# A change to a kernel

A Trainium2 kernel in raw Bass. Each change is traced through the code before it is run; then its result is given, and at the end why.

## The inputs

From the reference program:

~~~python
D_MODEL = 1024
BATCH = 1
SEQ = 128
DEPTH = 2
DEC_BATCH = 1
DEC_SEQ = 512
PAST_LEN = 128
GRID_W = 64
BLOCK = 128
A_HEADS = 8
A_KV_HEADS = 2
A_HEAD_DIM = 64
WINDOW = 128
B_HEADS = 4
B_DK = 128
B_DV = 128
CHUNK = 64
SHORT_CONV = 3
C_HEADS = 8
C_Q_LORA = 384
C_KV_LORA = 256
C_NOPE = 128
C_ROPE = 64
C_V = 128
D_FF = 2816
FFN_CONV = 3
ROPE_BASE = 10000.0
EPS = 1e-6
N_MOD = 6
A_Q = A_HEADS * A_HEAD_DIM
A_KV = A_KV_HEADS * A_HEAD_DIM
B_QK = B_HEADS * B_DK
B_VW = B_HEADS * B_DV
B_CONV_CH = 2 * B_QK + B_VW
EVEN_IN = A_Q + 2 * A_KV + B_CONV_CH + B_VW + 4 * B_HEADS
EVEN_OUT = A_Q + B_VW
ODD_IN = C_Q_LORA + C_KV_LORA + C_ROPE
kernel_name = "hybrid_diffusion_prefix_trunk_step"
~~~

The reference program's inputs, by name, type and shape:

~~~text
x_prompt: float32 [1, 128, 1024]
x_sample: float32 [1, 512, 1024]
cache_attn_k: float32 [1, 1, 128, 2, 64]
cache_attn_v: float32 [1, 1, 128, 2, 64]
state_delta_fwd: float32 [1, 1, 4, 128, 128]
state_delta_bwd: float32 [1, 1, 4, 128, 128]
cache_mla_ckv: float32 [1, 1, 128, 256]
cache_mla_kpe: float32 [1, 1, 128, 64]
c: float32 [1, 1024]
c_ctx: float32 [1024]
w_mod: float32 [2, 1024, 6144]
b_mod: float32 [2, 6144]
norm_pre: float32 [2, 2, 1024]
norm_post: float32 [2, 2, 1024]
ffn_w_up: float32 [2, 1024, 5632]
ffn_conv: float32 [2, 3, 5632]
ffn_w_down: float32 [2, 2816, 1024]
ev_w_in: float32 [1, 1024, 2832]
ev_conv: float32 [1, 3, 1536]
ev_a_log: float32 [1, 2, 4]
ev_dt_bias: float32 [1, 2, 4]
ev_sink: float32 [1, 8]
ev_out_norm: float32 [1, 128]
ev_w_out: float32 [1, 1024, 1024]
od_w_in: float32 [1, 1024, 704]
od_q_norm: float32 [1, 384]
od_kv_norm: float32 [1, 256]
od_w_q_up: float32 [1, 384, 1536]
od_w_kv_up: float32 [1, 256, 2048]
od_w_out: float32 [1, 1024, 1024]
~~~

## The kernel

This version passes the check below. Parts that the changes do not touch are left out, as marked.

~~~python
from contextlib import ExitStack
import numpy as np
import concourse.bass as bass
from concourse import mybir
ALU = mybir.AluOpType
ACT = mybir.ActivationFunctionType
AX_X = mybir.AxisListType.X
F32 = mybir.dt.float32
F32R = mybir.dt.float32r
P = 128
D = 1024
KD = D // P
PROMPT, SAMPLE, PAST = 128, 512, 128
P0, S0 = 1, 130
TW = 644
HW = TW // 2
# ... lines 17 to 23 left out
C_HEADS, C_Q, C_KV, C_NOPE, C_ROPE, C_V = 8, 384, 256, 128, 64, 128
D_FF = 2816
FCH = D_FF // P
FH = FCH // 2
# ... lines 28 to 74 left out
def build(nc, a, outs):
# ... lines 76 to 85 left out
    def S(name):
        if name not in sems:
            sems[name] = stack.enter_context(nc.semaphore(name))
        return sems[name]
# ... lines 90 to 94 left out
        before = NORMS[:[name for name, _, _ in NORMS].index(tag)]
# ... lines 96 to 115 left out
    def place(name, shape, off, dt=F32):
        return nc.alloc_sbuf_tensor_at(name, [P] + shape, dt, offset=BASE + 4 * off)
    R_X = region(KD * TW)
    R_H = region(2 * KD * TW)
    R_G = region(2 * al(FH * TW))
    R_F = region(KD * TW)
# ... lines 122 to 129 left out
    R_T = region(6 * al(TW))
    assert BASE + 4 * at[0] <= nc.sbuf_usable_end, (BASE + 4 * at[0], nc.sbuf_usable_end)
    X = place("x_t", [KD, TW], R_X)
    Hh = place("h_hi", [KD, TW], R_H, F32R)
    Hl = place("h_lo", [KD, TW], R_H + KD * TW, F32R)
    Gh = place("g_hi", [FH, TW], R_G, F32R)
    Gl = place("g_lo", [FH, TW], R_G + al(FH * TW), F32R)
    F = place("f_t", [KD, TW], R_F)
# ... lines 138 to 140 left out
    CT = place("consts", [N_CONST, P], R_CONST)
    VC = place("vec_cols", [512], R_VC)
    MOD = [place(f"mod{l}", [96], R_MOD + 96 * l) for l in range(2)]
    PA = [[place(f"pre_gain{l}{i}", [16], R_MOD + 192 + 16 * (2 * l + i)) for i in range(2)] for l in range(2)]
    PG = [[place(f"post_gain{l}{i}", [16], R_MOD + 256 + 16 * (2 * l + i)) for i in range(2)] for l in range(2)]
    EPSC = place("eps", [8], R_EPS)
    def tslot(name, i, shape=None):
        return place(name, shape or [TW], R_T + i * al(TW))
    SQ = [tslot("sq0", 0), tslot("sq1", 1)]
    ACC = tslot("sq_sum", 2)
    RST = tslot("rstd", 3)
    TN = [tslot("scaled0", 4), tslot("scaled1", 5)]
    U = [tslot("u0", 0), tslot("u1", 1)]
    Y = [tslot("conv0", 2), tslot("conv1", 3)]
    SILU_A = tslot("silu_a", 4)
# ... lines 156 to 161 stand in the diff
    SCR = place("silu_r", [16], R_SC + 32)
    QA = place("qa_ka_va", [6, TW], R_G)
    QKV = place("qkv_b", [12, TW], R_G + 6 * TW)
    SG = place("silu_gate", [4, TW], R_G + 18 * TW)
    AB = tslot("ab_rows", 4)
    KTOK = place("k_tok", [NT, 4, P], R_F)
    VTOK = place("v_tok", [NT, 4, P], R_F + NT * 4 * P)
    gate_at = [R_T + 5 * al(TW)]
    def gate(name, n):
        o = gate_at[0]
        gate_at[0] += al(n)
        assert gate_at[0] <= R_T + 6 * al(TW)
        return place(name, [n], o)
    ABC = gate("ab_cols", NT * 16)
    ZG = gate("gate_z", NT * 8)
# ... lines 177 to 184 left out
    EAL = gate("neg_exp_a_log", 8)
    ELC = [gate(f"tile_decay{c}", 4) for c in range(2)]
    def hslot(name, i, dt=F32):
        return place(name, [4, P], R_H + 512 * i, dt)
    DA = [hslot(f"d_a{c}", 9 * c + 0) for c in range(2)]
    DQ = [hslot(f"d_qk{c}", 9 * c + 1) for c in range(2)]
    QG = [hslot(f"q_decay{c}", 9 * c + 2) for c in range(2)]
    BS = [[hslot(f"level_b{c}{x}", 9 * c + (3, 7)[x]) for x in range(2)] for c in range(2)]
    VB = [hslot(f"v_beta{c}", 9 * c + 3) for c in range(2)]
    KBE = [hslot(f"k_beta_decay{c}", 9 * c + 7) for c in range(2)]
    ZS = [hslot(f"level_z{c}", 9 * c + 4) for c in range(2)]
    TS = [hslot(f"t_inv{c}", 9 * c + 5) for c in range(2)]
    UU = [hslot(f"u_tok{c}", 9 * c + 5) for c in range(2)]
    RS = [hslot(f"r_inv{c}", 9 * c + 6) for c in range(2)]
    WT = [hslot(f"w_t{c}", 9 * c + 6) for c in range(2)]
# ... lines 200 to 206 stand in the diff
    ASM = place("attn_small", [256], R_T + 3072)
    OA = [place(f"o_attn{s}", [512], R_F + 512 * s) for s in range(2)]
    KW = PAST + TW
    AKT = [place(f"k_attn{g}", [KW], R_F + 1024 + g * al(KW)) for g in range(2)]
    AV = place("v_attn_tok", [NT + 1, P], R_F + 1024 + 2 * al(KW))
    AKC = place("k_ctx_rows", [P], R_F + 1024 + 2 * al(KW) + (NT + 1) * P)
    AKO = place("k_out_rows", [P], R_F + 1024 + 2 * al(KW) + (NT + 2) * P)
    SNK = place("sink_b", [8], R_F + 1024 + 2 * al(KW) + (NT + 3) * P)
    SNK8 = place("sink_scaled", [8], R_F + 1024 + 2 * al(KW) + (NT + 3) * P + 8)
    g = [R_G]
    def gslot(name, shape, dt=F32):
        o = g[0]
        g[0] += al(int(np.prod(shape)))
        assert g[0] <= R_G + 2 * al(FH * TW) + KD * TW
        return place(name, shape, o, dt)
    CQ = gslot("cq", [3, TW])
    CKV = gslot("ckv", [2, KW])
    CQh = gslot("cq_hi", [3, TW], F32R)
    CQl = gslot("cq_lo", [3, TW], F32R)
# ... lines 226 to 229 left out
    QPE = [gslot(f"q_rope{s}", [TW]) for s in range(2)]
    QN = [gslot(f"q_nope{s}", [TW]) for s in range(2)]
# ... lines 232 to 235 left out
    CP = [place(f"c_probs{s}", [640], R_T + 640 * s) for s in range(2)]
    CPT = [place(f"c_probs_t{s}", [640], R_T + 1280 + 640 * s) for s in range(2)]
    CSM = place("c_small", [256], R_T + 2560)
    ROT = place("rotated", [512], R_T + 2816)
    PS = stack.enter_context(nc.psum_tensor("ps", [P, 8 * 512], F32))
    def bank(b, n=512, p=P):
        return PS[0:p, b * 512:b * 512 + n]
    def pair(b, n=HW, p=P):
        return PS[0:p, b * 512:(b + 2) * 512].rearrange("p (h c) -> p h c", c=512)[:, :, 0:n]
# ... lines 245 to 284 left out
    def compact(b, s, h=None):
        ap = bank(b, 256) if h is None else PS[:, b * 512 + 64 * h:b * 512 + 64 * h + 64]
# ... lines 287 to 291 left out
    def row(m, j):
        return m[:, j, :] if isinstance(j, int) else m[:, bass.ds(j, 1), :].rearrange("p o c -> p (o c)")
    def vcol(base, j):
        return VC[:, base + j:base + j + 1] if isinstance(j, int) else VC[:, bass.ds(j + base, 1)]
# ... lines 296 to 301 left out
    def att_copy_a(act, u):
        t, h = ALLU[u]
        c0, c1 = att_local(t)
# ... lines 305 to 307 left out
        act.activation(PT[u % 2][:, c0:c1], PS[:, 1024 + 512 * (u % 2) + c0:1024 + 512 * (u % 2) + c1], ACT.Copy
                       ).then_inc(S("a_pt"), 1)
    CSC, CTP, COUT = 4 * 512, 6 * 512, PS[:, 7 * 512 + 256:7 * 512 + 384]
# ... lines 311 to 314 left out
    with stack:
        block = stack.enter_context(nc.Block())
        @block.sync
        def _(sp):
            def raw_free(n):
                if not isinstance(n, int) or n >= 2:
                    sp.wait_ge(w_lo, n - 1)
            def load(n, src, slot=None, k=None):
# ... lines 323 to 325 left out
                sp.dma_start(RAW[slot][:, 0:k, 0:src.shape[-1]], src).then_inc(w_landed[slot], 16)
            def load_two(n, srcs):
                raw_free(n)
                for r in range(2):
                    sp.dma_start(RAW[n % 2][:, 0:BL[n][1], 64 * r:64 * r + 64], srcs[r]).then_inc(w_landed[n % 2], 16)
            def rows(dst, r0, src):
                sp.dma_start(dst[r0:r0 + src.shape[0], :], src).then_inc(S("vec_landed"), 16)
            consts = a["consts"].rearrange("p (c n) -> p c n", n=P)
            sp.dma_start(CT[:, 0:C_LEVEL, :], consts[:, 0:C_LEVEL, :]).then_inc(S("consts_landed"), 16)
            rows(VR[0], V_C, a["c_ctx"].rearrange("(k p) -> k p", p=P))
            rows(VR[0], V_C + 8, a["c"].rearrange("b (k p) -> (b k) p", p=P))
            rows(VR[0], V_PRE, a["norm_pre"].rearrange("l i (k p) -> (l i k) p", p=P))
            rows(VR[0], V_POST, a["norm_post"].rearrange("l i (k p) -> (l i k) p", p=P))
            rows(VR[0], V_ECONV, a["ev_conv"].rearrange("j t (k p) -> (j t k) p", p=P))
            rows(VR[0], V_QN, a["od_q_norm"].rearrange("j (k p) -> (j k) p", p=P))
            rows(VR[0], V_KVN, a["od_kv_norm"].rearrange("j (k p) -> (j k) p", p=P))
            rows(VR[0], V_ON, a["ev_out_norm"])
            fc = a["ffn_conv"].rearrange("l t (m p) -> (l t m) p", p=P)
            rows(VR[1], 0, fc[0:128, :])
            rows(VR[2], 0, fc[128:256, :])
            rows(VR[3], 0, fc[256:264, :])
            rows(VR[3], 8, a["b_mod"].rearrange("l (m p) -> (l m) p", p=P))
            for t in range(NT):
                src = a["x_prompt"][0] if t == 0 else a["x_sample"][0, (t - 1) * P:t * P, :]
                sp.dma_start(XR[t][:, :], src).then_inc(S("x_landed"), 16)
            wm = [a["w_mod"][l].rearrange("(k p) m -> p k m", p=P) for l in range(2)]
            for part in range(2):
# ... lines 353 to 359 stand in the diff
                load(c, ein_v[:, :, c * P:(c + 1) * P])
            load(22, ein_v[:, :, 22 * P:22 * P + 16])
            sp.dma_start(CT[:, C_LEVEL:, :], consts[:, C_LEVEL:, :]).then_inc(S("consts_landed"), 16)
            for m in range(2):
                load(N0_EVEN_OUT + m, eout_v[:, :, m * P:(m + 1) * P])
            sp.wait_ge(proj_done, N0_EVEN_IN + 23)
            for c, name in enumerate(("state_delta_fwd", "state_delta_bwd")):
                sp.dma_start(ST[c][:, :, :], a[name][0, 0].rearrange("h k v -> k h v")).then_inc(S("side_landed"), 16)
            sp.wait_ge(S("l2_done"), 8)
            for dst, name in ((DTB, "ev_dt_bias"), (EAL, "ev_a_log")):
                src = a[name][0].rearrange("(o d) h -> o (d h)", o=1).broadcast_to([P, 8])
                sp.dma_start(dst[:, :], src).then_inc(S("side_landed"), 16)
            for c, dst in enumerate((new_fwd, new_bwd)):
                sp.wait_ge(*both("state_done", c, NT))
                sp.dma_start(dst[0, 0].rearrange("h k v -> k h v"), ST[c][:, :, :]).then_inc(S("out_written"), 16)
            for c in range(2):
                sp.wait_ge(*both("o_done", c, NT))
            sp.dma_start(AKC[:, :], a["cache_attn_k"][0, 0].rearrange("t g d -> t (g d)")).then_inc(S("side_landed"), 16)
            sp.dma_start(AV[:, NT, :], a["cache_attn_v"][0, 0].rearrange("t g d -> t (g d)")).then_inc(S("side_landed"), 16)
            sp.dma_start(SNK[:, :], a["ev_sink"].broadcast_to([P, 8])).then_inc(S("side_landed"), 16)
            sp.wait_ge(S("k_out_rows"), 1)
# ... lines 381 to 397 stand in the diff
            def ffn_loads(l):
                for half in range(2):
                    n0, j0 = N0_FFN[l] + half * (2 * FH + KD), half * FH
                    with sp.Fori(0, FH) as j:
                        for b in range(2):
                            load(n0 + b + 2 * j, up_v[l][:, :, bass.ds(j * P + (b * D_FF + j0 * P), P)],
                                 slot=(n0 + b) % 2, k=KD)
                    n1 = n0 + 2 * FH
                    with sp.Fori(0, KD // 2) as i:
                        for b in range(2):
                            load(n1 + b + 2 * i, down_v[l][:, j0:j0 + FH, bass.ds(i * 2 * P + b * P, P)],
                                 slot=(n1 + b) % 2, k=FH)
            ffn_loads(0)
            for c in range(2):
                load(N0_ODD_IN + c, oin_v[:, :, c * P:(c + 1) * P])
            sp.wait_ge(*of("x", "post01", 2 * KD))
            sp.dma_start(CROW[:, :, :], a["cache_mla_ckv"][0, 0].rearrange("t (k c) -> t k c", c=P)).then_inc(S("side_landed"), 16)
            for r in range(2):
                sp.dma_start(KROW[:, 64 * r:64 * r + 64], a["cache_mla_kpe"][0, 0]).then_inc(S("side_landed"), 16)
# ... lines 417 to 419 left out
            for h in range(C_HEADS):
                nr, nq, nk, nv = odd_blocks(h)
                c0 = h * (C_NOPE + C_ROPE)
                if h % 2 == 0:
                    c1 = c0 + C_NOPE
                    load_two(nr, [qup_v[:, :, c:c + 64] for c in (c1, c1 + C_NOPE + C_ROPE)])
                load(nq, qup_v[:, :, c0:c0 + P])
                load(nk, kvup_v[:, :, 2 * P * h:2 * P * h + P])
                load(nv, kvup_v[:, :, 2 * P * h + P:2 * P * h + 2 * P])
                if h == 0:
                    sp.wait_ge(S("c_out_rows"), 2)
                    sp.dma_start(new_ckv[0, 0].rearrange("t (k c) -> t k c", c=P), CROW[:, :, :]).then_inc(S("out_written"), 16)
                    sp.dma_start(new_kpe[0, 0], KROW[:, 0:64]).then_inc(S("out_written"), 16)
# ... lines 433 to 435 left out
            for t in range(NT):
                sp.wait_ge(S("y_rows_a"), t + 1)
                sp.wait_ge(S("y_rows_v"), t + 1)
                dst = y_prompt[0] if t == 0 else y_sample[0, (t - 1) * P:t * P, :]
                sp.dma_start(dst, XR[t][:, :]).then_inc(S("out_written"), 16)
            sp.wait_ge(S("out_written"), 16 * (2 + 2 + 2 + NT))
        @block.gpsimd
        def _(pool):
            def lo(n, slot=None, k=None):
                slot = n % 2 if slot is None else slot
                k = BL[n][1] if k is None else k
                pool.wait_ge(w_hi, n + 1)
                pool.tensor_tensor(WL[slot][:, 0:k, :], RAW[slot][:, 0:k, :], WH[slot][:, 0:k, :].bitcast(F32),
                                   ALU.subtract).then_inc(w_lo, 1)
            def zero_gaps(sem, *matrices):
                for x in matrices:
                    pool.memset(x[:, :, 0:1], 0.0)
                    pool.memset(x[:, :, P0 + PROMPT:S0], 0.0)
                    last = pool.memset(x[:, :, S0 + SAMPLE:TW], 0.0)
# ... lines 455 to 461 stand in the diff
            for n in range(N0_EVEN_IN, N0_EVEN_IN + 23):
                lo(n + 2)
                if n == 2:
                    pool.wait_ge(S("x_turned"), 2 * NT)
                    pool.memset(QKV[:, :, 0:1], 0.0)
                    pool.memset(QKV[:, :, TW - 1:TW], 0.0).then_inc(S("qkv_edges"), 1)
            pool.wait_ge(S("kv_turned"), 2 * NT)
            zero_gaps(S("od_gaps"), OD[:, :, :])
            pool.wait_ge(S("consts_landed"), 32)
            for r in range(NT):
                def level(lv):
                    for c in range(2):
                        if lv == 0:
                            pool.wait_ge(*both("a_ready", c, r + 1))
                            if r > 0:
# ... lines 477 to 511 left out
            def ffn(l):
                pool.wait_ge(proj_done, N0_FFN[l])
                zero_gaps(S(f"gap_zeroed{l}"), *H2)
                for x in (Gh, Gl):
                    x = x[:, :, :].bitcast(F32)
                    pool.memset(x[:, :, 0:1], 0.0)
                    last = pool.memset(x[:, :, TW - 1:TW], 0.0)
                last.then_inc(S(f"g_edges{l}"), 1)
                for half in range(2):
                    n0 = N0_FFN[l] + half * (2 * FH + KD)
                    c0 = FH * (2 * l + half)
                    def body(j, ks):
                        for b in range(2):
                            lo(n0 + 2 + b + 2 * j, slot=(n0 + b) % 2, k=ks)
                        pool.wait_ge(S("g_hi_written"), c0 + 1 + j)
# ... lines 527 to 543 left out
        def _(act):
# ... lines 545 to 551 left out
            def squares(tag, src, ready, count):
                for k in range(count):
# ... lines 554 to 556 left out
                    act.activation(SQ[k % 2][:, 0:TW], src(k), ACT.Square).then_inc(S("norm_sq"), 1)
# ... lines 558 to 563 left out
            def pre_norm(tag, l, i, ready):
                squares(tag, lambda k: X[:, k, :], ready, KD)
                rstd(tag, D)
                for k in range(KD):
                    for q, c0, c1 in CONDS:
                        act.wait_ge(*of("scaled", tag, 2 * k + q + 1))
                        col = 2 * (3 * i * 8 + k) + q
                        act.activation(Hh[:, k, c0:c1], TN[k % 2][:, c0:c1], ACT.Identity,
                                       bias=MOD[l][:, col:col + 1]).then_inc(S("norm_hh"), 1)
            def post_norm(tag, n0):
                squares(tag, lambda k: F[:, k, :], lambda k: act.wait_ge(*evacuated(n0 + k)), KD)
                rstd(tag, D)
# ... lines 576 to 578 left out
            for t in range(NT):
                act.wait_ge(S("x_turned"), 2 * t + 1)
                act.activation(X[:, 0:4, TILES[t]:TILES[t] + P], bank(6).rearrange("p (k c) -> p k c", c=P),
# ... lines 582 to 637 left out
            for t in range(NT):
                act.wait_ge(S("kv_turned"), 2 * t + 1)
                act.activation(KTOK[:, t, :, :], bank(4 + 2 * (t % 2)).rearrange("p (h c) -> p h c", c=P), ACT.Copy
# ... lines 641 to 646 left out
            for r in range(NT):
                for c in range(2):
# ... lines 649 to 652 left out
                    act.activation(QG[c][:, :, :], q4(bank(4 * c + 2)), ACT.Exp).then_inc(S("eg"), 1)
                    act.wait_ge(*both("d_abs", c, r + 1))
                    act.activation(DQ[c][:, :, :], DQ[c][:, :, :], ACT.Exp, scale=-1.0).then_inc(S("d_exp"), 1)
                for lv in range(1, LEVELS):
                    for c in range(2):
                        act.wait_ge(*both("z_done", c, LEVELS * r + lv + 1))
                        act.activation(ZS[c][:, :, :], q4(bank(4 * c)), ACT.Copy).then_inc(S("z_written"), 1)
# ... lines 660 to 665 left out
                if r < NT - 1:
                    for c in range(2):
                        act.wait_ge(*both("uw_done", c, r + 1))
                        act.activation(UU[c][:, :, :], q4(bank(4 * c + 2)), ACT.Copy).then_inc(S("u_written"), 1)
# ... lines 670 to 690 left out
            for t in range(NT):
                act.wait_ge(S("va_turned"), t + 1)
                act.activation(AV[:, t, :], bank(6 + t % 2, P), ACT.Copy).then_inc(S("v_rows"), 1)
            def att_out(i, sem):
                t = ATT[i]
                act.wait_ge(S("oa_turned"), i + 1)
                act.activation(Hh[:, 0:4, TILES[t]:TILES[t] + P], q4(bank(6)), ACT.Copy).then_inc(S(sem), 1)
            for u, (t, h) in enumerate(ALLU):
                s = u % 2
                c0, c1 = att_local(t)
# ... lines 701 to 703 left out
                act.activation(PR[s][:, c0:c1], SM[s][:, c0:c1], ACT.Exp, bias=ASM[:, 64 + u:65 + u],
# ... lines 705 to 720 left out
            def ffn(l):
                for half in range(2):
                    n0 = N0_FFN[l] + half * (2 * FH + KD)
                    c0 = FH * (2 * l + half)
                    v0 = V_FCONV + (3 * l + 1) * 2 * FCH + half * FH
                    def body(j, ks):
                        c = c0 + j
# ... lines 728 to 763 left out
            act.activation(CKV[:, :, 0:PAST], bank(6, 256).rearrange("p (k c) -> p k c", c=P), ACT.Copy).then_inc(S("c_ctx"), 1)
            act.activation(KPT[:, 0:PAST], PS[:, 6 * 512 + 256:6 * 512 + 384], ACT.Copy).then_inc(S("c_ctx"), 1)
# ... lines 766 to 784 left out
            def head_evac(h):
# ... lines 786 to 788 left out
                todo = [(nq, halves(QN[h % 2][:, :]), pair(2 * (nq % 2))),
                        (nk, halves(KN[h % 2][:, :]), pair(2 * (nk % 2), KW // 2)),
                        (nv, VO[h % 2][:, :, :].rearrange("p t c -> p (t c)"), PS[:, 1024 * (nv % 2):1024 * (nv % 2) + 768])]
# ... lines 792 to 797 left out
            def odd_turned_copy(u):
# ... lines 799 to 803 left out
                if t != 0:
                    act.activation(CPT[s][:, 512:640], PS[:, CTP + 512:CTP + 640], ACT.Copy).then_inc(S("c_pt7"), 1)
                w = P if t == 0 else 512
                act.activation(CPT[s][:, 0:w], PS[:, CTP:CTP + w], ACT.Copy).then_inc(S("c_pt"), 1)
            head_evac(0)
            for u, (h, t) in enumerate(ODDU):
# ... lines 810 to 816 left out
                act.activation(CP[s][:, 0:w], PS[:, CSC:CSC + w], ACT.Exp, bias=CSM[:, 64 + u:65 + u],
# ... lines 818 to 831 left out
            for t in range(NT):
                act.wait_ge(S("y_turned"), 2 * t + 1)
                act.activation(XR[t][:, 0:512], bank(6), ACT.Copy).then_inc(S("y_rows_a"), 1)
        @block.vector
        def _(dve):
# ... lines 837 to 841 left out
            def sums(tag, count):
                for k in range(count):
# ... lines 844 to 849 left out
            def pre_norm(tag, l, i):
                sums(tag, KD)
                dve.wait_ge(*of("rstd", tag, 1))
                def lo(k):
                    for q, c0, c1 in CONDS:
                        col = 2 * (3 * i * 8 + k) + q
                        dve.wait_ge(*of("hh", tag, 2 * k + q + 1))
                        dve.scalar_tensor_tensor(Hl[:, k, c0:c1], TN[k % 2][:, c0:c1], MOD[l][:, col:col + 1],
                                                 Hh[:, k, c0:c1].bitcast(F32), ALU.add, ALU.subtract
                                                 ).then_inc(S("norm_hl"), 1)
                for k in range(KD):
                    for q, c0, c1 in CONDS:
                        if k >= 2:
                            dve.wait_ge(*of("hl", tag, 2 * (k - 2) + q + 1))
                        dve.scalar_tensor_tensor(TN[k % 2][:, c0:c1], X[:, k, c0:c1], PA[l][i][:, 2 * k + q:2 * k + q + 1],
                                                 RST[:, c0:c1], ALU.mult, ALU.mult).then_inc(S("norm_scaled"), 1)
# ... lines 866 to 868 left out
            def post_norm(tag, l, i):
                sums(tag, KD)
                dve.wait_ge(*of("rstd", tag, 1))
                for k in range(KD + 1):
                    if k < KD:
                        for q, c0, c1 in CONDS:
                            if k >= 2:
                                dve.wait_ge(*of("x", tag, 2 * (k - 2) + q + 1))
                            dve.scalar_tensor_tensor(TN[k % 2][:, c0:c1], F[:, k, c0:c1],
                                                     PG[l][i][:, 2 * k + q:2 * k + q + 1], RST[:, c0:c1],
                                                     ALU.mult, ALU.mult).then_inc(S("norm_delta"), 1)
                    if k >= 1:
                        for q, c0, c1 in CONDS:
                            dve.wait_ge(*of("delta", tag, 2 * (k - 1) + q + 1))
                            dve.tensor_tensor(X[:, k - 1, c0:c1], X[:, k - 1, c0:c1], TN[(k - 1) % 2][:, c0:c1], ALU.add
                                              ).then_inc(S("norm_x"), 1)
            def mod_columns(l, m0, m1, b, c0):
                step(dve.tensor_tensor(MOD[l][:, 2 * m0:2 * m1].rearrange("p (m q) -> p m q", q=2),
                                       PS[:, b * 512 + c0:b * 512 + c0 + 2 * (m1 - m0)].rearrange("p (m q) -> p m q", q=2),
                                       VC[:, V_BMOD + 48 * l + m0:V_BMOD + 48 * l + m1].unsqueeze(2).broadcast_to([P, m1 - m0, 2]),
                                       ALU.add))
            def gains(l, i, part, signal="dve_step"):
                dst, vec, op = ((PA, V_PRE, ALU.add), (PG, V_POST, ALU.mult))[part - 1]
                m0 = 2 * 8 * (3 * i + part)
                v0 = vec + (2 * l + i) * 8
                step(dve.scalar_tensor_tensor(
                    dst[l][i][:, :].rearrange("p (k q) -> p k q", q=2),
                    MOD[l][:, m0:m0 + 16].rearrange("p (k q) -> p k q", q=2), 1.0,
                    VC[:, v0:v0 + 8].unsqueeze(2).broadcast_to([P, 8, 2]), op, ALU.mult), signal)
            dve.memset(X[:, :, 0:1], 0.0)
            dve.memset(X[:, :, P0 + PROMPT:S0], 0.0)
            dve.memset(X[:, :, S0 + SAMPLE:TW], 0.0)
            dve.wait_ge(S("vec_turned"), 4)
            dve.tensor_copy(VC[:, 0:122], bank(4, 122)).then_inc(S("vec_cols"), 1)
            dve.tensor_copy(VC[:, 128:488], PS[:, 4 * 512 + 128:4 * 512 + 488]).then_inc(S("vec_cols"), 1)
            dve.wait_ge(S("exp_c"), 1)
            step(dve.tensor_scalar(SCR[:, :], SCE[:, :], 1.0, None, ALU.add))
            step(dve.reciprocal(SCR[:, :], SCR[:, :]))
            dve.tensor_tensor(SCX[:, :], SCR[:, :], VC[:, 0:16], ALU.mult).then_inc(S("silu_c"), 1)
            for t in range(NT):
# ... lines 909 to 915 stand in the diff
            for c in range(12):
                y, u = Y[c % 2], U[c % 2]
                dve.wait_ge(S("e_u"), c + 1)
                dve.wait_ge(*evacuated(6 + c))
                dve.scalar_tensor_tensor(y[:, 1:643], u[:, 0:642], VC[:, V_ECONV + c:V_ECONV + c + 1], y[:, 1:643],
                                         ALU.mult, ALU.add).then_inc(S("e_conv"), 1)
                dve.wait_ge(S("e_conv"), 2 * c + 1)
                dve.scalar_tensor_tensor(y[:, 1:643], u[:, 2:644], VC[:, V_ECONV + 24 + c:V_ECONV + 25 + c], y[:, 1:643],
                                         ALU.mult, ALU.add).then_inc(S("e_conv"), 1)
            for c in range(8):
                dve.wait_ge(*of("rstd", "l2", c + 1))
                dve.scalar_tensor_tensor(QKV[:, c, 1:643], QKV[:, c, 1:643], P ** -0.5 if c < 4 else 1.0,
                                         [ACC, RST][c % 2][:, 1:643], ALU.mult, ALU.mult).then_inc(S("l2_done"), 1)
            dve.wait_ge(S("ab_turned"), NT)
            step(dve.tensor_copy(ABC[:, :], bank(6, NT * 16)))
# ... lines 931 to 943 left out
            for t in range(NT):
                dve.wait_ge(S("kv_turned"), 2 * t + 2)
                dve.tensor_copy(VTOK[:, t, :, :], q4(bank(5 + 2 * (t % 2)))).then_inc(S("v_tok"), 1)
            dve.wait_ge(S("decay_cols"), 1)
            for d in range(2):
                dve.tensor_copy(gates(GC)[:, :, d, :], PS[:, 20 * d:20 * d + 20].rearrange("p (t h) -> p t h", h=4))
            step(dve.tensor_copy(GT[:, :], PS[:, 40:80]))
# ... lines 951 to 954 left out
            for r in range(NT):
                n0, t0 = LEVELS * r, (LEVELS - 1) * r
                for c in range(2):
# ... lines 958 to 961 left out
                    dve.tensor_tensor(DQ[c][:, :, :], q4(bank(4 * c + 2)), per_head(GC, g0), ALU.subtract).then_inc(S("d_args"), 1)
                for c in range(2):
# ... lines 964 to 968 left out
                    for h in range(4):
                        last = dve.scalar_tensor_tensor(DA[c][:, h, :], PS[:, 4 * c * 512 + P * h:4 * c * 512 + P * h + P],
                                                        BETA[:, g0 + h:g0 + h + 1], DQ[c][:, h, :], ALU.mult, ALU.mult)
                    last.then_inc(S("a_ready"), 1)
                for c in range(2):
# ... lines 974 to 976 left out
                    dve.tensor_tensor(RS[c][:, :, :], q4(bank(4 * c)), ident4, ALU.add).then_inc(S("r_written"), 1)
                for lv in range(1, LEVELS):
# ... lines 979 to 988 left out
                    if lv == 1:
                        for c in range(2):
# ... lines 991 to 993 left out
                            dve.tensor_tensor(DQ[c][:, :, :], q4(bank(4 * c + 1)), DQ[c][:, :, :], ALU.mult
# ... lines 995 to 1002 left out
                for c in range(2):
                    dve.wait_ge(*both("uw_done", c, r + 1))
                    if r < NT - 1:
                        dve.tensor_copy(WT[c][:, :, :], q4(bank(4 * c + 3))).then_inc(S("w_written"), 1)
                for c in range(2):
                    if r < NT - 1:
                        dve.wait_ge(*both("ws_done", c, r + 1))
                        dve.wait_ge(*both("u_written", c, r + 1))
                        dve.tensor_tensor(VB[c][:, :, :], UU[c][:, :, :], q4(bank(4 * c)), ALU.subtract).then_inc(S("v_new"), 1)
                    else:
                        dve.tensor_copy(VB[c][:, :, :], q4(bank(4 * c + 2))).then_inc(S("v_new"), 1)
                for c in range(2):
# ... lines 1015 to 1017 left out
                    if r < NT - 1:
                        for h in range(4):
                            q0 = (4 * c + 2) * 512 + P * h
                            last = dve.scalar_tensor_tensor(ST[c][:, h, :], ST[c][:, h, :], ELC[c][:, h:h + 1],
                                                            PS[:, q0:q0 + P], ALU.mult, ALU.add)
                        last.then_inc(S("state_done"), 1)
                    else:
                        dve.tensor_copy(ST[c][:, :, :], q4(bank(4 * c + 2))).then_inc(S("state_done"), 1)
                    dst = OD[:, :, T0:T0 + P]
                    first = r < 2 or (r == NT - 1 and c == 0)
                    if first:
                        dve.tensor_copy(dst, q4(bank(4 * c + 1))).then_inc(S("o_done"), 1)
                    else:
# ... lines 1031 to 1034 left out
                        dve.tensor_tensor(dst, dst, q4(bank(4 * c + 1)), ALU.add).then_inc(S("o_done"), 1)
# ... lines 1036 to 1048 left out
            def rope(dst, b, turned, n):
                dve.wait_ge(turned, n)
                step(dve.tensor_tensor(ROT[:, :], bank(b), CT[:, C_SIN:C_SIN + 4, :].rearrange("p a b -> p (a b)"), ALU.mult))
# ... lines 1052 to 1054 left out
            dve.tensor_copy(AKO[:, :], PS[:, 5 * 512 + P:5 * 512 + 2 * P]).then_inc(S("k_out_rows"), 1)
# ... lines 1056 to 1058 left out
            for g2 in range(2):
# ... lines 1060 to 1062 left out
                dve.tensor_copy(AKT[g2][o, 0:PAST], PS[o, 5 * 512:5 * 512 + P])
                for q, c0, c1 in CONDS:
                    dve.tensor_copy(AKT[g2][o, PAST + c0:PAST + c1], QA[o, 4, c0:c1])
            step(dve.tensor_scalar(SNK8[:, :], SNK[:, :], A_HD ** 0.5, None, ALU.mult), "k_attn")
            def att_scale(u):
                t, h = ALLU[u]
                i = ATT.index(t)
                dve.wait_ge(S("a_sink"), u + 1)
                step(dve.tensor_tensor(ASM[:, u:u + 1], ASM[:, 128 + u:129 + u], ASM[:, 192 + u:193 + u], ALU.add))
                step(dve.reciprocal(ASM[:, u:u + 1], ASM[:, u:u + 1]))
                dve.wait_ge(S("a_pv"), u + 1)
                if h == 0 and i >= 2:
                    dve.wait_ge(S("oa_turned"), i - 1)
                q0 = (4 + u % 2) * 512 + 64 * h
                dve.tensor_scalar(OA[i % 2][:, 64 * h:64 * h + 64], PS[:, q0:q0 + 64], ASM[:, u:u + 1], None, ALU.mult
                                  ).then_inc(S("oa_scaled"), 1)
            def att_lo(i):
                t = ATT[i]
# ... lines 1081 to 1086 stand in the diff
                dve.wait_ge(S("a_scores"), u + 1)
                if u >= 2:
                    dve.wait_ge(S("a_exp"), u - 1)
                dve.tensor_tensor_reduce(SM[s][:, c0:c1], PS[:, 512 * s + c0:512 * s + c1],
                                         CT[:, C_AMASK:C_AMASK + 4, :].rearrange("p a b -> p (a b)")[:, c0:c1],
                                         1.0, SNK8[:, h:h + 1], ALU.add, ALU.max, ASM[:, u:u + 1]).then_inc(S("a_rowmax"), 1)
                dve.wait_ge(S("a_rowmax"), u + 1)
# ... lines 1094 to 1107 stand in the diff
                        gains(l, i, 1)
                    gains(l, i, 2)
            def out_evac(n0):
                for m in range(8):
                    dve.wait_ge(proj_done, n0 + m + 1)
                    dve.tensor_copy(halves(F[:, m, :]), pair(2 * ((n0 + m) % 2))).then_inc(evac_v, 1)
            def ffn(l):
                for half in range(2):
                    n0 = N0_FFN[l] + half * (2 * FH + KD)
                    c0 = FH * (2 * l + half)
                    v0 = V_FCONV + 3 * l * 2 * FCH + half * FH
                    def body(j):
                        c = c0 + j
                        for b in range(2):
                            dve.wait_ge(evac_a, before(n0, False) + b + 1 + 2 * j)
                            y, u = Y[b], U[b]
# ... lines 1124 to 1175 left out
            dve.tensor_copy(CROW[:, :, :], bank(6, 256).rearrange("p (k c) -> p k c", c=P)).then_inc(S("c_out_rows"), 1)
            dve.tensor_copy(KROW[:, :], PS[:, 6 * 512 + 256:6 * 512 + 384]).then_inc(S("c_out_rows"), 1)
# ... lines 1178 to 1190 left out
            for u, (h, t) in enumerate(ODDU):
# ... lines 1192 to 1194 left out
                dve.tensor_reduce(CSM[:, u:u + 1], PS[:, CSC:CSC + w], AX_X, ALU.max).then_inc(S("c_rowmax"), 1)
# ... lines 1196 to 1212 left out
            for t in range(NT):
                dve.wait_ge(S("y_turned"), 2 * t + 2)
                dve.tensor_copy(XR[t][:, 512:1024], bank(7)).then_inc(S("y_rows_v"), 1)
        @block.tensor
        def _(pe):
# ... lines 1218 to 1225 left out
            def proj(n, x, slot=None, k=None, width=HW, free=None):
                slot = n % 2 if slot is None else slot
                k = BL[n][1] if k is None else k
                pe.wait_ge(w_lo, n + 1)
                if free is None:
                    free = [evacuated(n - 2)] if n >= 2 else []
                for sem, value in free:
                    pe.wait_ge(sem, value)
                w = (WH[slot], WL[slot])
                b = 2 * slot
                split_mm([bank(b, width), bank(b + 1, width)], lambda kk, i: w[i][:, kk, :],
                         lambda kk, i, hf: x[i][:, kk, hf * width:(hf + 1) * width], k).then_inc(proj_done, 1)
            def stat(sem, src, b=4):
                for hf in range(2):
                    last = pe.matmul(bank(b + hf, HW), ONES, src[:, hf * HW:(hf + 1) * HW], start=True, stop=True)
                last.then_inc(sem, 1)
            def norm_stat(tag):
                pe.wait_ge(*of("sum", tag, CHUNKS[tag]))
# ... lines 1244 to 1253 stand in the diff
                turn(PS[:, 4 * 512 + 128 * b:4 * 512 + 128 * b + n], VR[b][0:n, :], n).then_inc(S("vec_turned"), 1)
            pe.wait_ge(S("x_landed"), 16 * NT)
            for t in range(NT):
                for part, sem in ((0, "x_evac_a"), (1, "x_evac_v")):
                    if t:
                        pe.wait_ge(S(sem), t)
                    for k in range(4):
                        last = turn(PS[:, (6 + part) * 512 + P * k:(6 + part) * 512 + P * k + P],
# ... lines 1262 to 1270 stand in the diff
            pe.wait_ge(*of("rstd", "pre00", 1))
            pe.wait_ge(S("gap_zeroed_e"), 1)
            pe.wait_ge(*of("hl", "pre00", 2 * KD))
            for n in range(23):
                proj(n, H)
            for c in range(8):
                if c >= 2:
                    pe.wait_ge(*of("ln", "l2", c - 1))
                pe.wait_ge(*of("sq", "l2", c + 1))
                stat(S("norm_stat"), SQ[c % 2], 4 + 2 * (c % 2))
            pe.wait_ge(*evacuated(22))
            pe.wait_ge(*of("ln", "l2", 8))
            for t in range(NT):
                turn(PS[:, 6 * 512 + 16 * t:6 * 512 + 16 * t + 16], AB[0:16, TILES[t]:TILES[t] + P], 16).then_inc(S("ab_turned"), 1)
            pe.wait_ge(S("l2_done"), 8)
            pe.wait_ge(S("gate_z"), 1)
            for t in range(NT):
                for kind, sem in ((1, "k_tok"), (2, "v_tok")):
# ... lines 1289 to 1291 left out
                    for h in range(4):
                        last = turn(PS[:, b * 512 + P * h:b * 512 + P * h + P], QKV[:, 4 * kind + h, TILES[t]:TILES[t] + P])
                    last.then_inc(S("kv_turned"), 1)
            pe.wait_ge(S("log_decay"), 1)
            pe.matmul(PS[:, 0:20], const(C_TRIU), gates(G)[:, :, 0, :], start=True, stop=True)
            pe.matmul(PS[:, 20:40], const(C_TRIL), gates(G)[:, :, 1, :], start=True, stop=True)
            pe.matmul(PS[:, 40:80], ONES, G[:, :], start=True, stop=True).then_inc(S("decay_cols"), 1)
# ... lines 1299 to 1302 left out
            def hb(b, h):
                return PS[:, b * 512 + P * h:b * 512 + P * h + P]
# ... lines 1305 to 1390 left out
            for t in range(NT):
                if t >= 2:
                    pe.wait_ge(S("v_rows"), t - 1)
                turn(hb(6 + t % 2, 0), QA[:, 5, TILES[t]:TILES[t] + P]).then_inc(S("va_turned"), 1)
            pe.wait_ge(S("side_landed"), 16 * 7)
            turn(hb(5, 0), AKC[:, :])
            turn(hb(5, 1), QA[:, 4, P0:P0 + P]).then_inc(S("ka_turned"), 1)
            for c in range(5):
                if c == 4:
                    pe.wait_ge(S("a_roped"), 1)
                pe.matmul(bank(c % 4), const(C_SWAP), QA[:, c, S0:S0 + SAMPLE], start=True, stop=True).then_inc(S("a_swapped"), 1)
# ... lines 1402 to 1404 left out
            def att_scores(u):
# ... lines 1406 to 1409 left out
                for c, kt_tile in att_tiles(t):
                    k0 = 0 if kt_tile == NT else PAST + TILES[kt_tile]
                    last = pe.matmul(PS[:, 512 * (u % 2) + c:512 * (u % 2) + c + P], q, kt[:, k0:k0 + P], start=True, stop=True)
                last.then_inc(S("a_scores"), 1)
            def att_turn(u):
# ... lines 1415 to 1418 left out
                for c, _ in att_tiles(t):
                    last = turn(PS[:, 1024 + 512 * (u % 2) + c:1024 + 512 * (u % 2) + c + P], PR[u % 2][:, c:c + P])
                last.then_inc(S("a_turned"), 1)
            def att_values(u):
# ... lines 1423 to 1427 left out
                out = PS[:, (4 + u % 2) * 512 + 64 * h:(4 + u % 2) * 512 + 64 * h + 64]
# ... lines 1429 to 1431 left out
                                     start=(x == 0), stop=(x == len(tiles) - 1))
                last.then_inc(S("a_pv"), 1)
            def att_out(i):
                pe.wait_ge(S("oa_scaled"), 8 * (i + 1))
                if i:
                    pe.wait_ge(S("oa_lo"), i)
                for k in range(4):
                    last = turn(hb(6, k), OA[i % 2][:, P * k:P * k + P])
                last.then_inc(S("oa_turned"), 1)
            for u in range(len(ALLU) + 2):
                if u < len(ALLU):
                    att_scores(u)
                if 1 <= u <= len(ALLU):
                    att_turn(u - 1)
                if u >= 2:
# ... lines 1447 to 1455 stand in the diff
            pe.wait_ge(S("on_lo"), 1)
            pe.wait_ge(S("o_attn_gaps"), 1)
            for m in range(8):
                proj(N0_EVEN_OUT + m, H)
            def ffn(l, tag):
                pe.wait_ge(S(f"gap_zeroed{l}"), 1)
                pe.wait_ge(S(f"g_edges{l}"), 1)
                pe.wait_ge(*of("hl", tag, 2 * KD))
                for half in range(2):
                    n0 = N0_FFN[l] + half * (2 * FH + KD)
                    with pe.Fori(0, FH) as j:
                        for b in range(2):
                            proj(n0 + b + 2 * j, H, slot=(n0 + b) % 2, k=KD,
                                 free=[(evac_v, before(n0, True) - 1 + b), (evac_a, before(n0, False) - 1 + b + 2 * j)])
                    pe.wait_ge(S("g_lo_written"), FH * (2 * l + half + 1))
# ... lines 1471 to 1481 left out
            for k in range(2):
                turn(hb(6, k), CROW[:, k, :])
            turn(hb(6, 2), KROW[:, :]).then_inc(S("c_ctx_turned"), 1)
# ... lines 1485 to 1491 left out
            pe.matmul(bank(7), const(C_SWAP), KPT[:, PAST + S0:PAST + S0 + SAMPLE], start=True, stop=True).then_inc(S("k_swapped"), 1)
            pe.wait_ge(S("c_ctx"), 2)
            pe.wait_ge(S("ckv_scaled"), 2)
            for k in range(2):
                turn(hb(6, k), CKV[:, k, PAST + P0:PAST + P0 + P])
            turn(hb(6, 2), KPT[:, PAST + P0:PAST + P0 + P]).then_inc(S("c_out_turned"), 1)
            def head_proj(h):
# ... lines 1499 to 1511 left out
                for kt_tile in range(NT + 1):
                    k0 = 0 if kt_tile == NT else PAST + TILES[kt_tile]
                    last = split_mm([PS[:, 1024 * slot + P * kt_tile:1024 * slot + P * kt_tile + P]],
                                    lambda kk, i: c[i][:, kk, k0:k0 + P], lambda kk, i, _: (WH, WL)[i][slot][:, kk, :], 2)
                last.then_inc(proj_done, 1)
            def rope_swap(i):
# ... lines 1518 to 1523 left out
                pe.matmul(bank(6), const(C_SWAP), QPE[i % 2][:, S0:S0 + SAMPLE], start=True, stop=True).then_inc(S("q_swapped"), 1)
            def c_scores(u):
# ... lines 1526 to 1534 left out
                for c0, k0, w in areas:
                    pe.matmul(PS[:, c0:c0 + w], q, KN[h % 2][:, k0:k0 + w], start=True, stop=False)
                    last = pe.matmul(PS[:, c0:c0 + w], qr, KPE[h % 2][:, k0:k0 + w], start=False, stop=True)
                last.then_inc(S("c_scores"), 1)
            def c_turn(u):
# ... lines 1540 to 1547 left out
                for x in range(1 if t == 0 else 5):
                    last = turn(PS[:, CTP + P * x:CTP + P * x + P], CP[u % 2][:, P * x:P * x + P])
# ... lines 1550 to 1584 left out
            for t in range(NT):
                for part, sem in ((0, "y_rows_a"), (1, "y_rows_v")):
                    if t:
                        pe.wait_ge(S(sem), t)
                    for k in range(4):
                        last = turn(hb(6 + part, k), X[:, 4 * part + k, TILES[t]:TILES[t] + P])
# ... lines 1591 to 1595 left out
_OUTS = [(1, PROMPT, D), (1, SAMPLE, D), (1, 1, PROMPT, 2, A_HD), (1, 1, PROMPT, 2, A_HD),
# ... lines 1597 to 1609 left out
~~~

## The check

Each version is built for the chip and then run in the instruction-level simulator with its race detector on. The run must end, and the outputs must be finite and agree with the reference within bounds. A version can fail by a data race, a semaphore race, a deadlock, NaN or inf, wrong values, a read of memory that it has not written, or a refusal by the build. The simulator fills memory that was never written with NaN and refuses most reads of bytes that still belong to an earlier tile.

## Change 1, to the kernel above

~~~diff
--- before.py
+++ after.py
@@ -156,6 +156,7 @@
     GP = tslot("gated", 5)
     MWS = [place("w_shift", [KD, D], R_H), place("w_scale", [KD, D], R_G + NT * D)]
     XR = [place(f"x_rows{t}", [D], R_G + D * t) for t in range(NT)]
+    MROW0 = place("mod_first_rows", [2 * D], R_T + 1024)
     VR = [place(f"vec_rows{b}", [P], R_T + P * b) for b in range(4)]
     SCX = place("silu_c", [16], R_SC)
     SCE = place("silu_e", [16], R_SC + 16)
@@ -200,7 +201,8 @@
     KL = [hslot(f"k_state{c}", 9 * c + 8) for c in range(2)]
     ST = [hslot(f"state{c}", 18 + c) for c in range(2)]
     OD = place("o_delta", [4, TW], R_G + 14 * TW)
-    MW = [place(f"w_mod_raw{s}", [KD, P], R_G + 6 * TW + s * KD * P) for s in range(4)]
+    MW = [place(f"w_mod_raw{s}", [KD, 2 * P], R_G + 6 * TW + s * 2 * KD * P) for s in range(2)]
+    MROW = [place(f"mod_rows{s}", [2 * P], R_T + 3328 + 2 * P * s) for s in range(2)]
     SM = [place(f"scores{s}", [512], R_T + 512 * s) for s in range(2)]
     PR = [place(f"probs{s}", [512], R_T + 1024 + 512 * s) for s in range(2)]
     PT = [place(f"probs_t{s}", [512], R_T + 2048 + 512 * s) for s in range(2)]
@@ -353,7 +355,7 @@
                 for q in range(2):
                     m0 = part * D + q * D // 2
                     sp.dma_start(MWS[part][:, :, q * D // 2:(q + 1) * D // 2], wm[0][:, :, m0:m0 + D // 2]
-                                 ).then_inc(S("mod_first_landed"), 16)
+                                 ).then_inc(S(f"mod_landed{2 + 2 * part + q}"), 16)
             for c in range(4):
                 load_two(c, [ein_v[:, :, 64 * h:64 * h + 64] for h in (c, c + 4)])
             for c in range(4, 22):
@@ -381,17 +383,16 @@
             sp.dma_start(new_k[0, 0].rearrange("t g d -> t (g d)"), AKO[:, :]).then_inc(S("out_written"), 16)
             sp.wait_ge(S("v_rows"), 1)
             sp.dma_start(new_v[0, 0].rearrange("t g d -> t (g d)"), AV[:, 0, :]).then_inc(S("out_written"), 16)
-            for l, first, count in ((0, 16, 8), (1, 0, 12)):
-                done = 16 + 32 * l
-                for s in range(4):
+            for l, first, count, done in ((0, 2 * D, 8, 0), (1, 0, 12, 16)):
+                for s in range(2):
                     if l:
-                        sp.wait_ge(S("mod_block_done"), done + s - 3)
-                    m0 = (first + s) * P
-                    sp.dma_start(MW[s][:, :, :], wm[l][:, :, m0:m0 + P]).then_inc(S(f"mod_landed{s}"), 16)
+                        sp.wait_ge(S("mod_rows_done"), 4 + done + s - 1)
+                    m0 = first + 2 * P * s
+                    sp.dma_start(MW[s][:, :, :], wm[l][:, :, m0:m0 + 2 * P]).then_inc(S(f"mod_landed{s}"), 16)
                 with sp.Fori(1, count) as i:
-                    for s in range(4):
-                        sp.wait_ge(S("mod_block_done"), 4 * i + (done + s - 3))
-                        sp.dma_start(MW[s][:, :, :], wm[l][:, :, bass.ds(i * 4 * P + (first + s) * P, P)]
+                    for s in range(2):
+                        sp.wait_ge(S("mod_rows_done"), 2 * i + (4 + done + s - 1))
+                        sp.dma_start(MW[s][:, :, :], wm[l][:, :, bass.ds(i * 4 * P + (first + 2 * P * s), 2 * P)]
                                      ).then_inc(S(f"mod_landed{s}"), 16)
             for m in range(2, 8):
                 load(N0_EVEN_OUT + m, eout_v[:, :, m * P:(m + 1) * P])
@@ -455,7 +456,7 @@
                 last.then_inc(sem, 1)
             H2 = (Hh[:, :, :].bitcast(F32), Hl[:, :, :].bitcast(F32))
             pool.memset(EPSC[:, :], EPS).then_inc(S("eps_set"), 1)
-            pool.wait_ge(S("mod_block_done"), 16)
+            pool.wait_ge(S("mod_rows_done"), 4)
             zero_gaps(S("gap_zeroed_e"), *H2)
             lo(0)
             lo(1)
@@ -909,7 +910,10 @@
                 dve.wait_ge(S("x_turned"), 2 * t + 2)
                 dve.tensor_copy(X[:, 4:8, TILES[t]:TILES[t] + P], q4(bank(7))).then_inc(S("x_evac_v"), 1)
             dve.wait_ge(S("eps_set"), 1)
-            dve.wait_ge(S("mod_block_done"), 16)
+            for q in range(4):
+                dve.wait_ge(S("mod_rows_done"), q + 1)
+                dve.tensor_copy(MROW0[0:2, 512 * q:512 * q + 512], bank(q, p=2)).then_inc(S("mod_rows"), 1)
+            dve.wait_ge(S("mod_turned"), 4)
             mod_columns(0, 0, 16, 5, 0)
             gains(0, 0, 1, "mod_ready")
             pre_norm("pre00", 0, 0)
@@ -1081,6 +1085,11 @@
                 dve.wait_ge(S("oa_hi"), i + 1)
                 dve.tensor_tensor(Hl[:, 0:4, TILES[t]:TILES[t] + P], q4(bank(6)),
                                   Hh[:, 0:4, TILES[t]:TILES[t] + P].bitcast(F32), ALU.subtract).then_inc(S("oa_lo"), 1)
+            def mod_rows(u):
+                dve.wait_ge(S("mod_rows_done"), 4 + u + 1)
+                if u >= 2:
+                    dve.wait_ge(S("mod_turned"), 4 + u - 1)
+                dve.tensor_copy(MROW[u % 2][0:2, :], bank(7, 256, 2)).then_inc(S("mod_rows"), 1)
             for u, (t, h) in enumerate(ALLU):
                 s = u % 2
                 c0, c1 = att_local(t)
@@ -1094,14 +1103,17 @@
                 dve.tensor_scalar(ASM[:, 64 + u:65 + u], ASM[:, u:u + 1], -A_HD ** -0.5, None, ALU.mult).then_inc(S("a_max"), 1)
                 if u >= 2:
                     att_scale(u - 2)
+                if u >= 1:
+                    mod_rows(u - 1)
                 if h == 4 and t != ATT[0]:
                     att_lo(ATT.index(t) - 1)
             att_scale(len(ALLU) - 2)
             att_scale(len(ALLU) - 1)
             att_lo(NT - 1)
-            dve.wait_ge(S("mod_block_done"), 96)
-            mod_columns(0, 16, 48, 7, 0)
-            mod_columns(1, 0, 48, 7, 64)
+            mod_rows(39)
+            dve.wait_ge(S("mod_turned"), 4 + 40)
+            mod_columns(0, 16, 48, 7, 352)
+            mod_columns(1, 0, 48, 7, 352 + 64)
             for l in range(2):
                 for i in range(2):
                     if (l, i) != (0, 0):
@@ -1244,10 +1256,15 @@
                 stat(S("norm_stat"), ACC)
             def turn(out, src, rows=P):
                 return pe.transpose(out, src, IDENT[0:rows, 0:rows])
-            def mod_block(w, c, out):
+            def mod_part(w, c0, n, b):
                 for k in range(KD):
-                    last = pe.matmul(PS[:, out:out + 2], w[:, k, c:c + P], SCX[:, k:16:8], start=(k == 0), stop=(k == KD - 1))
-                last.then_inc(S("mod_block_done"), 1)
+                    last = pe.matmul(bank(b, n, 2), SCX[:, k:16:8], w[:, k, c0:c0 + n], start=(k == 0), stop=(k == KD - 1))
+                last.then_inc(S("mod_rows_done"), 1)
+            def mod_turn(q, rows, n, b, c0):
+                pe.wait_ge(S("mod_rows"), q + 1)
+                for j in range(n):
+                    last = turn(PS[:, b * 512 + c0 + 2 * j:b * 512 + c0 + 2 * j + 2], rows[0:2, P * j:P * j + P], 2)
+                last.then_inc(S("mod_turned"), 1)
             pe.wait_ge(S("consts_landed"), 16)
             pe.wait_ge(S("vec_landed"), 16 * 12)
             for b, n in enumerate((122, 128, 128, 104)):
@@ -1262,9 +1279,11 @@
                                     XR[t][:, (4 * part + k) * P:(4 * part + k + 1) * P])
                     last.then_inc(S("x_turned"), 1)
             pe.wait_ge(S("silu_c"), 1)
-            pe.wait_ge(S("mod_first_landed"), 64)
-            for j in range(16):
-                mod_block(MWS[j // 8], P * (j % 8), 5 * 512 + 2 * j)
+            for q in range(4):
+                pe.wait_ge(S(f"mod_landed{2 + q}"), 16)
+                mod_part(MWS[q // 2], 512 * (q % 2), 512, q)
+            for q in range(4):
+                mod_turn(q, MROW0[:, 512 * q:512 * q + 512], 4, 5, 8 * q)
             H = (Hh, Hl)
             pe.wait_ge(S("mod_ready"), 1)
             norm_stat("pre00")
@@ -1447,9 +1466,11 @@
                     att_values(u - 2)
                 if u % 8 == 3 and u > 8:
                     att_out(u // 8 - 1)
-                for j in range(2 * u, min(2 * u + 2, 80)):
-                    pe.wait_ge(S(f"mod_landed{j % 4}"), 16 * (j // 4 + 1))
-                    mod_block(MW[j % 4], 0, 7 * 512 + 2 * j)
+                if 1 <= u <= 40:
+                    mod_turn(4 + u - 1, MROW[(u - 1) % 2], 2, 7, 352 + 4 * (u - 1))
+                if u < 40:
+                    pe.wait_ge(S(f"mod_landed{u % 2}"), 16 * (u // 2 + 1))
+                    mod_part(MW[u % 2], 0, 2 * P, 7)
             att_out(NT - 1)
             pe.wait_ge(S("oa_hi"), NT)
             pe.wait_ge(S("oa_lo"), NT)
~~~

### Trace

Step 1, the hunks in order.
- MROW0: 2048 words at R_T+1024.
- MW: two buffers of [8, 256] at R_G+6*TW. MROW: two of 256 words at R_T+3328.
- SP: the four first weight loads signal mod_landed2 to mod_landed5. The later loads carry 256 columns each, over two slots, gated by mod_rows_done.
- Pool: waits mod_rows_done 4 before zeroing H.
- DVE: copies banks 0 to 3, two partitions, to MROW0, then waits mod_turned 4.
- DVE: new mod_rows(u), copying bank 7 columns 0:256 to MROW[u % 2].
- DVE: mod_rows(u-1) inside the attention loop, mod_rows(39) after it, and mod_columns reading bank 7 from column 352.
- PE: mod_block becomes mod_part (rows) and mod_turn (transposes), used at the start and in the attention loop.

Step 2, space. MW occupied 4*1024 = 4096 words and now occupies 2*2048 = 4096, ending at R_G+3864+4096 = R_G+7960, below OD at R_G+9016. MROW ends at R_T+3840. R_T holds at least 6*644 = 3864 words. ASM ends at R_T+3328 and PT at R_T+3072, so MROW touches neither. Space closes.

Step 3, operands. mod_part's stationary operand is SCX[:, k:16:8], two columns, and w is moving with 512 or 256 columns. The output is 2 partitions by at most 512 fp32, one bank, as the Trainium skill's PSUM page demands. Start at k = 0 and stop at k = 7 delimit each group. mod_turn transposes [2, 128] with a 2x2 identity into [128, 2] at c0+2j, which is the (m q) order mod_columns reads. All operands are legal.

Step 4, first phase values. For q = 0..3, MWS[q // 2] columns 512*(q % 2) enter bank q. The semaphore mod_landed{2+q} matches SP's 2 + 2*part + q. DVE waits mod_rows_done q+1, copies bank q, and raises mod_rows to q+1. PE mod_turn(q) waits q+1 and writes bank 5 columns 8q..8q+7. After four, mod_turned = 4 and columns 0..31 are full, as mod_columns(0, 0, 16, 5, 0) requires. MROW0 is written before it is read.

Step 5, what else lives under MROW0? SQ[1] starts at R_T+al(644) and is 644 wide. Unless al adds hundreds of words, it covers about R_T+648 to R_T+1292, crossing MROW0's first 260 or so words. ACT writes it with `act.activation(SQ[k % 2][:, 0:TW], src(k), ACT.Square)`. DVE writes MROW0 before its `pre_norm("pre00", 0, 0)` consumes the squares. Does ACT's square for k = 1 wait for the turns? The `ready` of pre00 and lines 554 to 556 are left out. If it waits only for X, the accesses race; if it waits for mod_ready, they do not. ACC and TN are written by DVE after its wait for mod_turned 4, so they are ordered. This place remains a possible fault.

Step 6, the later loads. Layer 0 has count 8, two slots: units 0 to 15. Layer 1 has 12: units 16 to 39. At layer 0, i = 1, s = 0, SP waits 2+4+0-1 = 5, so unit 0, the slot's previous user, is finished. At layer 1, s = 0, the wait is 4+16-1 = 19, so unit 14 is finished. At i = 11, s = 1 it is 22+4+16+0 = 42, so unit 37 is finished before unit 39 loads. PE unit u waits mod_landed{u % 2} at 16*(u // 2 + 1). Names 0 and 1 are distinct from 2 to 5. Counts agree.

Step 7, bank 7 in the loop. mod_part(u) writes columns 0:256 of two partitions. DVE waits mod_rows_done 4+u+1 and copies. PE's next bank 7 write is mod_turn for u, behind mod_rows 4+u+1. So PE writes and the DVE read do not meet. Transposes fall at 352+4u; the last, u = 39, ends at 512. Layer 0's 16 units fill 352..415 and layer 1 begins at 416, matching mod_columns. MROW reuse at u waits mod_turned 4+u-1, meaning unit u-2 is turned. This closes too.

Step 8, can the loop's waits form a cycle? `for u in range(len(ALLU) + 2)` on PE: five tiles by eight heads give 40, so u runs 0..41. Trip 0: scores 0, mod_part(0). Trip 1: scores 1, turn 0, then mod_turn(4) waits mod_rows 5. DVE trip 1 executes mod_rows(0), which needs mod_rows_done 5 from PE trip 0. That proceeds.

A middle trip, u = 20: PE issues att_values(18), then mod_turn(23) waits mod_rows 24. DVE trip 20 executes att_scale(18), needing a_pv 19, already issued by PE in this trip, then mod_rows(19). That proceeds.

Step 9, the last trips. DVE trip 39 ends with mod_rows(38), so mod_rows = 4+39 = 43. After the loop DVE issues, in this order:
`att_scale(len(ALLU) - 2)`
`att_scale(len(ALLU) - 1)`
`att_lo(NT - 1)`
`mod_rows(39)`.

att_scale(39) contains `dve.wait_ge(S("a_pv"), u + 1)`, which is a_pv 40. att_lo(4) in turn needs the last att_out, after PE's loop.

PE trip 40: att_values(38) raises a_pv to 39. Then `if 1 <= u <= 40: mod_turn(4 + u - 1, ...)` gives q = 43, and `pe.wait_ge(S("mod_rows"), q + 1)` waits for 44. The only increment that reaches 44 is mod_rows(39). att_values(39), which raises a_pv to 40, stands in PE trip 41, behind that wait.

So PE waits for DVE's mod_rows(39), and DVE waits in att_scale(39) for PE's att_values(39). Could another instruction supply either count? mod_rows is incremented only by the four first copies and by mod_rows(u); a_pv is incremented once per att_values. Neither queue can pass its own wait. The cycle is closed on every schedule.

Step 10, remaining places. Pool's mod_rows_done 4 means all MWS reads are finished before H is zeroed, and XR was read earlier on PE. DVE's final mod_turned 44 equals 4+40, but it is never reached.

Step 11, weighing. The possible overlap of SQ[1] and MROW0 would be met earlier, but it depends on lines left out. The circular wait at PE trip 40 is certain from the printed lines, whatever the timing. The forecast is that the run stops with PE waiting on mod_rows 44 and DVE on a_pv 40; an earlier report of the step 5 race is the main alternative.

Verdict before the run: it deadlocks (chance of passing: 2 in 100).

### Result

The version deadlocked.

~~~text
DeadlockException: Deadlock detected!
simulate(): machine quiescent with 24 timeline(s) still parked — deadlock:
  core 0 I-10676: parked on SemWait { wait: SyncWait { sync_type: semaphore, id: 212, ant_name: Some("mod_rows"), wait_mode: sem_ge_imm, wait_value: Some(44), wait_reg: None }, receive_overhead_ns: 29 }
  core 0 I-2224: parked on SemWait { wait: SyncWait { sync_type: semaphore, id: 188, ant_name: Some("oa_turned"), wait_mode: sem_ge_imm, wait_value: Some(5), wait_reg: None }, receive_overhead_ns: 8 }
  core 0 I-360: parked on SemWait { wait: SyncWait { sync_type: semaphore, id: 101, ant_name: Some("w_lo_written"), wait_mode: sem_ge_imm, wait_value: Some(26), wait_reg: None }, receive_overhead_ns: 0 }
  core 0 I-5233: parked on SemWait { wait: SyncWait { sync_type: semaphore, id: 187, ant_name: Some("a_pv"), wait_mode: sem_ge_imm, wait_value: Some(40), wait_reg: None }, receive_overhead_ns: 7 }
  core 0 I-966: parked on SemWait { wait: SyncWait { sync_type: semaphore, id: 100, ant_name: Some("w_hi_written"), wait_mode: sem_ge_imm, wait_value: Some(26), wait_reg: None }, receive_overhead_ns: 35 }
[cut]
~~~

## Trying a fix

Step 9 found this fault: the message parks one wait on `mod_rows` 44 and another on `a_pv` 40, its two sides. A repair must issue `mod_rows(39)` before `att_scale(39)`; placed after `att_scale(38)`, it continues the loop's order.

~~~diff
--- before.py
+++ after.py
@@ -1109,7 +1109,7 @@
                     att_lo(ATT.index(t) - 1)
             att_scale(len(ALLU) - 2)
+            mod_rows(39)
             att_scale(len(ALLU) - 1)
             att_lo(NT - 1)
-            mod_rows(39)
             dve.wait_ge(S("mod_turned"), 4 + 40)
             mod_columns(0, 16, 48, 7, 352)
~~~

PE trip 40 raises `a_pv` to 39 before its turn, so `att_scale(38)` ends. `mod_rows(39)` needs `mod_rows_done` 44 and `mod_turned` 42, both from earlier PE trips, and lifts `mod_rows` to 44. PE then reaches `att_values(39)`. No count or address changes. The later reads of bank 7 and reuse of the row buffers have not yet run; they look ordered by `mod_turned` 44, so a hidden fault is possible but less likely than a pass. Chance of passing: 89 in 100.

The patched version passed the check.

The pass confirms that the unit 39 copy, issued before `att_scale(39)`, lets both queues finish, and that the bank 7 reads and later reuse of the row buffers are clean in the check; the patched version was not run on a chip. The patch cures the fault by order alone. All of change 1 stays. The word "must" in the try was too strict: moving the last `mod_turn` on PE behind `att_out(NT - 1)` would also open this cycle with the vector queue left as it was, though that version was not run. The second tail `att_scale` now follows one more copy, as each in-loop `att_scale` follows the previous trip's copy.

## Why change 1 failed

The rule, from the code's order and the message, is that a wait must not precede on its queue what the awaited increment depends on. Before the change `mod_block` waited for no vector copy, and the vector queue met `mod_block_done` 96 only after its tail. The Trainium skill calls VectorE's queue strict FIFO and keeps matmuls in program order, so a chip would hang too (not run).

The trace in hindsight. The forecast of a deadlock was right, and step 9 decided it. Step 5 rested on left-out lines about the readiness of pre00's squares and the size of `al`; the failing run reports no race there. `MROW0` is untouched by the repair and stands in the patched version, whose pass settles that doubt for the check, though not for a chip.

To carry over. When a loop is software-pipelined across two in-order queues, run the drained tail by hand: for each step moved after the loop, list its wait and check that the other queue can issue the matching increment without needing a later step of the same tail.
